# A change to a kernel

A Trainium2 kernel in raw Bass. Each change is traced through the code before it is run; then its result is given, and at the end why.

## The inputs

From the reference program:

~~~python
D_MODEL = 1024
BATCH = 1
SEQ = 256
DEPTH = 1
D_MIX = D_MODEL
LRU_WIDTH = D_MIX // 4
LRU_BLOCKS = 4
LRU_CONV = 4
LRU_C = 8.0
HG_HEADS = 4
HG_DK = 64
HG_DV = 64
HG_CHUNK = 64
ATT_HEADS = 8
ATT_HD = 64
MOBA_BLOCK = 256
MOBA_TOPK = 3
Q_BLOCK = 64
D_FF = 4 * D_MODEL
EPS = 1e-6
NEG = -1e30
TINY = 1e-30
SPLITS = (LRU_WIDTH, LRU_WIDTH,
          HG_HEADS * HG_DK, HG_HEADS * HG_DK, HG_HEADS * HG_DV, HG_HEADS * HG_DV,
          ATT_HEADS * ATT_HD, ATT_HEADS * ATT_HD, ATT_HEADS * ATT_HD)
D_IN = sum(SPLITS)
D_OUT_CAT = LRU_WIDTH + HG_HEADS * HG_DV + ATT_HEADS * ATT_HD
GLA_HEADS = 4
GLA_DK = 128
GLA_DV = 256
GLA_RANK = 16
GLA_TAU = 16.0
GLA_CHUNK = 64
GLA_QK = GLA_HEADS * GLA_DK
GLA_V = GLA_HEADS * GLA_DV
SGU_GROUPS = 8
SGU_CH = D_MODEL // SGU_GROUPS
SGU_W = SGU_GROUPS * SGU_CH
SGU_CHUNK = 128
PEER_HEADS = 8
PEER_NKEYS = 128
PEER_NEXP = PEER_NKEYS * PEER_NKEYS
PEER_DQ = 256
PEER_TOPK = 16
PEER_BLOCK = 128
IN_WIDTH = sum(IN_SIZES)
def setup_inputs(seed=0):
    out = dict(first_inputs(seed))
    for name, value in second_inputs(seed + 1).items():
        if name != "x":
            out[name + "_2"] = value
    return out
def setup_inputs(seed=0):
    import zlib
    import numpy as np
    out = dict(_drawn_inputs(seed))
    spreads = {}
    factors = {'lru_ba': 8.0,
     'lru_bx': 8.0,
     'hg_norm_w': 4.724,
     'lru_out_norm': 2.936,
     'b_ada_2': 4.011,
     'norm1_w_2': 8.0,
     'b_alpha_2': 8.0,
     'gla_norm_w_2': 8.0,
     'sgu_ln_w_2': 8.0,
     'sgu_ln_b_2': 8.0,
     'sgu_b_2': 8.0,
     'norm2_w_2': 8.0,
     'peer_w_q_2': 8.0,
     'peer_keys1_2': 8.0,
     'peer_keys2_2': 8.0,
     'peer_down_2': 8.0,
     'peer_up_2': 8.0,
     'final_norm_w_2': 2.818}
    for name, (base, spread) in spreads.items():
        noise = np.random.default_rng([zlib.crc32(name.encode()), seed]).standard_normal(out[name].shape)
        drawn = base * np.exp(spread * noise) if base else spread * noise
        out[name] = __import__('jax').numpy.asarray(drawn.astype(out[name].dtype))
    for name, factor in factors.items():
        out[name] = (out[name] * factor).astype(out[name].dtype)
    return out
~~~

## The kernel

This version passes the check below. Parts that the changes do not touch are left out, as marked.

~~~python
import concourse.bass as bass
from concourse import mybir
from concourse.alu_op_type import AluOpType as ALU
from contextlib import ExitStack
import numpy as np
F32 = mybir.dt.float32
F32R = mybir.dt.float32r
U32 = mybir.dt.uint32
BF16 = mybir.dt.bfloat16
ACT = mybir.ActivationFunctionType
AX = mybir.AxisListType
P = 128
D = 1024
T = 256
TT = T // P
KC = D // P
EPS = 1e-6
LOG_TINY = float(np.log(np.float32(1e-30)))
NEXP_ROWS = 128
R = 4
N_IN_F, N_IN_M, N_WOUT, N_FFN, N_IN2_F, N_IN2_M, N_WOUT2, N_WQ, N_PEER = 16, 8, 8, 32, 8, 48, 8, 16, NEXP_ROWS
T_IN_F = 0
T_IN_M = T_IN_F + N_IN_F
T_WOUT = T_IN_M + N_IN_M
T_FFN = T_WOUT + N_WOUT
T_IN2_F = T_FFN + 2 * N_FFN
T_IN2_M = T_IN2_F + N_IN2_F
T_WOUT2 = T_IN2_M + N_IN2_M
T_WQ = T_WOUT2 + N_WOUT2
T_PEER = T_WQ + N_WQ
T_UP = T_PEER + N_PEER
# ... lines 32 to 38 stand in the diff
READ_OUT = {"in_M": "in_m", "wout": "x1_done", "ffn": "x2_done", "m_v": "v_out", "m_r": "r_out",
            "m_ga": "ga_out", "m_gb": "gb_out", "m_su": "su_out", "m_sv": "sv_out", "wout2": "x3_done"}
def acc_freed(group, bank):
    before = GROUPS[:GROUPS.index(group)]
    if not before or group == "peer":
        return None
    last = before[-1]
    return ("turned_xg", turn(last[:-2], 4, bank + 1)) if last in TRANSPOSES else (READ_OUT[last], bank + 1)
def acc_filled(group, bank):
    before = GROUPS[:GROUPS.index(group)]
# ... lines 49 to 68 left out
class Steps:
    def __init__(self, eng, sem):
        self.eng, self.sem, self.n = eng, sem, 0
    def __call__(self, ins):
        ins.then_inc(self.sem, 1)
        self.n += 1
        return self.n
    def sync(self):
        self.eng.wait_ge(self.sem, self.n)
def build(nc, x, stream, ada, cols, rows, lru_w, hgmask, causal, alibi, iota, walr, wup, sguw, keys, out):
    ctx = ExitStack()
    with ctx:
# ... lines 81 to 83 left out
        def S(name):
            if name not in sems:
                sems[name] = ctx.enter_context(nc.semaphore(name))
            return sems[name]
# ... lines 88 to 92 left out
        ua = sb("ua", [P, 2, T])
        uh = sb("uh", [P, 2, T], F32R)
        ul = sb("ul", [P, 2, T], F32R)
        xs = sb("xs", [P, TT * D])
        ident = sb("ident", [P, P])
        col = sb("col", [P, NCOLS])
        st = sb("st", [P, 64])
        mod = sb("mod", [P, 32])
        arena = sb("arena", [P, 32768])
# ... lines 102 to 109 left out
        top = [0]
# ... lines 111 to 118 left out
            return a
        xn = take(2048, TT, D)
# ... lines 121 to 127 stand in the diff
        zF = take(4096, 16, T)
        zM = take(2048, TT, D)
        y = take(2048, TT, D)
        adar = take(4096, R, 1024)
        lw = take(256, 4, 64)
        c8 = take(2)
        tiny = take(16)
        xc, la, lb_, lc, ld, gy = (take(512, 2, T) for _ in range(6))
# ... lines 136 to 141 stand in the diff
        attx = take(512, 4, P)
        msk = take(1024, 8, P)
# ... lines 144 to 149 left out
        hss, hrs = take(8), take(8)
        top[0] = shared
# ... lines 152 to 158 stand in the diff
        gla_w = tmp
        sgw = take(1024, 8, P)
        caus = take(128)
        wal = take(128, KC, 16)
# ... lines 163 to 166 left out
        top[0] = shared
        pq = take(4096, 16, T)
        top[0] = 16384
# ... lines 170 to 193 left out
        bank = [ctx.enter_context(nc.psum_tensor(f"bank{i}", [P, 512], F32)) for i in range(8)]
        def c_(name, j=None, n=1):
            a, b = COLS[name]
            return col[:, a:b] if j is None else col[:, a + j:a + j + n]
        def s_(k, n=2):
# ... lines 199 to 202 left out
        ada_full = [S(f"ada_full{s}") for s in range(R)]
        hi_done, lo_done, tile_used = S("hi_done"), S("lo_done"), S("tile_used")
        acc_ready = S("acc_ready")
        ada_used = S("ada_used")
        block = ctx.enter_context(nc.Block())
        @block.sync
        def _(sp):
            def tile(slot, row, free):
                if free is not None:
                    sp.wait_ge(lo_done, free)
                sp.dma_start(raw[:, slot, :], stream[bass.ds(row, P), :]).then_inc(raw_full[slot], 16)
# ... lines 214 to 216 left out
            sp.dma_start(ident[:, :], iota[:, P:2 * P]).then_inc(S("ident_in"), 16)
            for n in range(R):
                tile(n, n * P, None)
            sp.dma_start(lw.rearrange("p a b -> p (a b)"), lru_w).then_inc(S("consts1_in"), 16)
            sp.dma_start(msk.rearrange("p a b -> p (a b)").bitcast(U32), hgmask).then_inc(S("consts1_in"), 16)
# ... lines 222 to 253 stand in the diff
                .then_inc(S("consts2_in"), 16)
# ... lines 255 to 284 stand in the diff
            sp.wait_ge(S("turned_lo"), turn("wq", 4, 4))
            sp.dma_start(ky.rearrange("p a b -> p (a b)"), keys).then_inc(S("keys_in"), 16)
            with sp.Fori(0, (T_UP + HALF - T_WQ) // R) as i:
                for u in range(R):
                    tile(u, i * (R * P) + (T_WQ + 8 + u) * P, i * R + (T_WQ + 8 - R + u + 1))
# ... lines 290 to 293 left out
            sp.dma_start(fin_w, rows[:, 4 * D:5 * D].to_broadcast([P, D])).then_inc(S("last_in"), 16)
# ... lines 295 to 302 left out
        def _(pool):
            def lo(slot, count):
                pool.wait_ge(hi_done, count)
                nc.gpsimd.tensor_tensor(wlo[:, slot, :], raw[:, slot, :], whi[:, slot, :].bitcast(F32),
                                        ALU.subtract).then_inc(lo_done, 1)
# ... lines 308 to 312 left out
            def rstd(sem, count, src, dst, n, scale, done):
                pool.wait_ge(sem, count)
                own(nc.gpsimd.tensor_scalar(dst, src, scale, EPS, ALU.mult, ALU.add))
                own.sync()
                nc.gpsimd.tensor_tensor(dst, dst, neghalf[:, 0:n], ALU.pow).then_inc(done, 1)
# ... lines 318 to 323 stand in the diff
            nc.gpsimd.memset(ones, 1.0).then_inc(S("ones_set"), 1)
            own.sync()
            rstd(S("squares"), squared("mix"), s_(SS["mix"]), rs("mix"), 2, 1.0 / D, S("roots"))
# ... lines 327 to 330 left out
            def level_diff(l):
# ... lines 332 to 335 left out
                nc.gpsimd.tensor_tensor(hdec[:, l % 2, :].rearrange("p (a n) -> p a n", n=2 * h), g_,
                    g_[:, :, h - 1:h].to_broadcast([P, 256 // h, 2 * h]), ALU.subtract).then_inc(S("h_diff"), 1)
            def level_qk(l):
# ... lines 339 to 343 left out
                d_, k_, q_, K_, Q_ = (t_.rearrange(sh, two=2, h=h) for t_ in
                                      (hdec[:, l % 2, :], kf, qf, hK[:, l % 2, :], hQ[:, l % 2, :]))
                nc.gpsimd.tensor_tensor(K_[:, :, 0, :], k_[:, :, 0, :], d_[:, :, 0, :], ALU.mult)
                nc.gpsimd.tensor_tensor(Q_[:, :, 1, :], q_[:, :, 1, :], d_[:, :, 1, :], ALU.mult).then_inc(S("h_qk"), 1)
# ... lines 348 to 383 left out
        def _(act):
# ... lines 385 to 430 left out
            for k, src in enumerate((h1, h2)):
# ... lines 432 to 435 left out
                nc.scalar.activation(src, src, ACT.Ln, bias=1.0).then_inc(S("hf_ln"), 1)
# ... lines 437 to 456 left out
            for h in range(8):
# ... lines 458 to 464 left out
                if h == 4:
                    act.wait_ge(S("lru_m2"), 1)
                    nc.scalar.activation(lc, lc, ACT.Sqrt, scale=-1.0).then_inc(S("lru_sqrt"), 1)
# ... lines 468 to 475 left out
            for tt in range(TT):
                sums(y[:, tt, 512:1024], tt, 512, xn, s_(SS["att"]), S("squares"))
            upper("y")
            his(T_WOUT + R, T_FFN + R)
            for tt in range(TT):
# ... lines 481 to 507 stand in the diff
            act.wait_ge(S("squares"), squared("fin"))
            for tt in range(TT):
                act.wait_ge(S("fin_done"), tt + 1)
                sums(xres[:, tt, :], tt, D, xn, s_(SS["n1"]), S("squares"))
            upper("in2")
            def read_out(group, tiles_end, dst, func, sum_to=None):
                for b in range(4):
                    if b < 3:
                        act.wait_ge(acc_ready, acc_filled(group, b))
                    else:
                        act.wait_ge(tile_used, tiles_end)
# ... lines 519 to 527 left out
            for tt in range(TT):
                nc.scalar.activation(xn[:, tt, :], msv[:, tt, :], ACT.Square, bias=s_(SS["sgm"])[:, tt:tt + 1],
                                     accum_out=s_(SS["sgv"])[:, tt:tt + 1]).then_inc(S("squares"), 1)
# ... lines 531 to 539 left out
            nc.scalar.activation(t3, t1, ACT.Exp, scale=-1.0 / 16).then_inc(S("g_dec"), 1)
            act.wait_ge(S("g_diffx"), 1)
            nc.scalar.activation(t1[:, :, 0:P], t1[:, :, 0:P], ACT.Exp, scale=-1.0 / 16)
            nc.scalar.activation(t1[:, :, P:T], tG[:, :, P:T], ACT.Exp, scale=1.0 / 16).then_inc(S("g_dec"), 1)
# ... lines 544 to 566 left out
            def expert_units(c, i):
                k = i * R if i is not None else 0
                act.wait_ge(tile_used, k + (T_PEER + c + 1))
                dst = arena[:, c * T:(c + 1) * T] if i is None else arena[:, bass.ds(i * (R * T) + c * T, T)]
# ... lines 571 to 586 left out
            def expert_upper(c, i, ahead=True):
# ... lines 588 to 592 left out
                src = arena[:, c * T:(c + 1) * T] if i is None else arena[:, bass.ds(i * (R * T) + c * T, T)]
# ... lines 594 to 615 left out
        def _(pe):
            def f_tile(slot, count, dst, turned=None):
# ... lines 618 to 625 left out
                last.then_inc(tile_used, 1)
            def m_tile(slot, count, ah, al, group=None, start=False, final=False):
                pe.wait_ge(lo_done, count)
                start = start or group is not None
                for b in range(4):
# ... lines 631 to 639 left out
                    if b == 3:
                        last.then_inc(tile_used, 1)
# ... lines 642 to 650 left out
            def transposes(group, name, src):
                pe.wait_ge(S("unturned"), turn(name, 2, 2))
                for b in range(4):
                    freed = acc_freed(group, b)
                    if freed:
                        pe.wait_ge(S(freed[0]), freed[1])
# ... lines 657 to 666 left out
            for n in range(2, R):
                pe.wait_ge(S("in_f"), n - 1)
                f_tile(n, n + 1, bank[4 + n % 2][:, 0:T])
            with pe.Fori(0, N_IN_F // R - 1) as i:
                for u in range(R):
                    pe.wait_ge(S("in_f"), i * R + (R + u - 1))
                    f_tile(u, i * R + (R + u + 1), bank[4 + u % 2][:, 0:T])
            def lru_gates():
                pe.wait_ge(S("consts1_in"), 64)
                pe.wait_ge(S("xc_done"), 1)
                for g in range(2):
                    for c in range(2):
                        for b in range(2):
                            ps = slice(64 * b, 64 * b + 64)
                            last = nc.tensor.matmul(bank[4 + g][ps, c * T:(c + 1) * T], lw[ps, 2 * g + c, :],
# ... lines 682 to 702 stand in the diff
                    pe.wait_ge(S("a_max"), h)
                q_, k_ = zF[ps, 8 + h // 2, :], zF[ps, 12 + h // 2, :]
# ... lines 705 to 723 left out
            def level_scores(l):
# ... lines 725 to 744 left out
                for n in range(4):
                    tt, c = n // 2, n % 2
                    for odd in range(2):
# ... lines 748 to 751 left out
                        if n == 3:
# ... lines 753 to 760 stand in the diff
                    a_scores(l + 1)
                if l:
# ... lines 763 to 769 stand in the diff
                    last = nc.tensor.transpose(bank[3][:, tt * T + c * P:tt * T + (c + 1) * P],
                                               xc[:, c, tt * P:(tt + 1) * P], ident[:, :])
            last.then_inc(S("lru_tr"), 1)
            pe.wait_ge(S("h_acc"), 18)
            for tt in range(TT):
                for h in range(4):
                    dst = bank[5][:, tt * T + h * 64:tt * T + (h + 1) * 64]
                    last = nc.tensor.matmul(dst, att[:, 4 * (h % 2) + 2 * tt + h // 2, :], zM[:, tt, h * 64:(h + 1) * 64],
                                            start=True, stop=(tt == 0))
                    if tt:
# ... lines 780 to 792 stand in the diff
                    m_tile(slot, count_, uh[:, u, :], ul[:, u, :], **kw)
                f_tile(base % R, base + 1, bank[4][:, 0:T], name_of_turn)
                f_tile((base + 1) % R, base + 2, bank[5][:, 0:T])
# ... lines 796 to 816 stand in the diff
                                        stop=(k == KC - 1))
            last.then_inc(S("alr"), 1)
            m_group(T_IN2_M, "m_sv")
# ... lines 820 to 837 left out
            for tt in range(TT):
# ... lines 839 to 841 left out
                last.then_inc(S("g_sc"), 1)
# ... lines 843 to 845 left out
            last.then_inc(S("g_sc"), 1)
            m_group(T_IN2_M + 32, "m_ga")
            pe.wait_ge(S("g_at"), 3)
            for tt in range(TT):
                for h in range(4):
                    dst = bank[4 + 2 * tt + h // 2][:, (h % 2) * T:(h % 2 + 1) * T]
                    last = nc.tensor.matmul(dst, AT[:, 4 * tt + h, :], mv[:, tt, h * T:(h + 1) * T],
                                            start=True, stop=(tt == 0))
                    if tt:
                        last = nc.tensor.matmul(dst, AT[:, 8 + h, :], mv[:, 0, h * T:(h + 1) * T],
                                                start=False, stop=True)
# ... lines 857 to 869 stand in the diff
                pe.wait_ge(S("pq_out"), n - 1)
                f_tile((T_WQ + n) % R, T_WQ + n + 1, bank[4 + n % 2][:, 0:T])
            with pe.Fori(0, N_WQ // R - 1) as i:
# ... lines 873 to 936 left out
        def _(v):
            own = Steps(v, S("dve_steps"))
            tst, tsc, ttt, stt = nc.vector.tensor_tensor, nc.vector.tensor_scalar, nc.vector.tensor_tensor, \
# ... lines 940 to 943 left out
            def scaled(name, key):
                v.wait_ge(S("roots"), rooted(name))
                for tt in range(TT):
                    tsc(xn[:, tt, :], xres[:, tt, :], rs(key, tt), None, ALU.mult).then_inc(S("unturned"), 1)
            def turned(group, name, gains, shifts=None):
                def lower_part(b):
                    v.wait_ge(S("turned_hi"), turn(name, 4, b + 1))
                    ttt(xl[:, 2 * b:2 * b + 2, :], xg[:, 2 * b:2 * b + 2, :],
                        xh[:, 2 * b:2 * b + 2, :].bitcast(F32), ALU.subtract).then_inc(S("turned_lo"), 1)
                for b in range(4):
                    v.wait_ge(acc_ready, acc_filled(group, b))
                    for j in range(2):
                        k = 2 * b + j
                        src = bank[b][:, j * T:(j + 1) * T]
                        if gains is None:
                            ins = nc.vector.tensor_copy(xg[:, k, :], src)
                        elif shifts is None:
                            ins = tsc(xg[:, k, :], src, gains[:, k:k + 1], None, ALU.mult)
                        else:
                            ins = tsc(xg[:, k, :], src, gains[:, k:k + 1], shifts[:, k:k + 1], ALU.mult, ALU.add)
                        if j:
                            ins.then_inc(S("turned_xg"), 1)
# ... lines 966 to 986 stand in the diff
                else:
                    v.wait_ge(tile_used, tiles_end)
            v.wait_ge(S("col_in"), 16)
# ... lines 990 to 995 stand in the diff
                        v.wait_ge(tile_used, i * 2 + (a + u + 1))
                        d_ = dst[:, bass.ds(i * 2 + (j0 + u), 1), :]
                        src = bank[4 + u][:, 0:T].unsqueeze(1)
                        if scale is None:
                            nc.vector.tensor_copy(d_, src).then_inc(done, 1)
                        else:
                            tsc(d_, src, scale, None, ALU.mult).then_inc(done, 1)
            z, s, s2, acc, m = (tiny[:, 2 * j:2 * j + 2] for j in range(5))
            def series(terms):
# ... lines 1005 to 1028 stand in the diff
            for j in (2, 1, 0):
                own.sync()
                for c in range(2):
                    last = stt(xc[:, c, 3 - j:T], zF[:, c, 0:T - 3 + j], c_("convw", 4 * c + j),
                               xc[:, c, 3 - j:T], ALU.mult, ALU.add)
# ... lines 1034 to 1038 left out
            ttt(gy, gy, zF[:, 2:4, :], ALU.mult).then_inc(S("gy_arg"), 1)
            f_ = zF[:, 6:8, :]
            stt(h1, f_, -1.0, f_, ALU.mult, ALU.max).then_inc(S("hf_abs"), 1)
# ... lines 1042 to 1048 left out
            stt(h2, hb, -1.0, hb, ALU.mult, ALU.max).then_inc(S("hf_abs"), 1)
# ... lines 1050 to 1059 left out
            v.wait_ge(S("ones_set"), 1)
# ... lines 1061 to 1067 left out
            def level_acc(l):
                for odd in range(2):
# ... lines 1070 to 1072 left out
                    src = bank[4 + odd][:, :].rearrange("p (a b) -> p a b", a=4)
                    dst = att[:, 4 * odd:4 * odd + 4, :]
                    mk = msk[:, l:l + 1, :].bitcast(U32).to_broadcast([P, 4, P])
                    if l:
                        nc.vector.copy_predicated(dst, mk, src).then_inc(S("h_acc"), 1)
# ... lines 1078 to 1095 left out
            for l in range(8):
# ... lines 1097 to 1100 left out
                if l == 3:
# ... lines 1102 to 1104 left out
                    stt(lc, la, 1.0, lc, ALU.add, ALU.mult).then_inc(S("lru_m2"), 1)
                if l == 5:
                    v.wait_ge(S("lru_sqrt"), 1)
                    own(ttt(ld, ld, lc, ALU.mult)); own.sync()
                    for c in range(2):
# ... lines 1110 to 1117 stand in the diff
                                      bank[4 + odd][:, 0:T].rearrange("p (a b) -> p a b", a=2))\
                    .then_inc(S("h_acc"), 1)
# ... lines 1120 to 1144 left out
            for tt in range(TT):
                yv = y[:, tt, 256:512].rearrange("p (h e) -> p h e", h=4)
                own(ttt(yv, yv, hrs[:, 4 * tt:4 * tt + 4].unsqueeze(2).to_broadcast([P, 4, 64]), ALU.mult))
            own.sync()
# ... lines 1149 to 1157 stand in the diff
                    xv = xres[:, b // 2, (b % 2) * 512:(b % 2 + 1) * 512]
                    ttt(xv, xv, bank[b][:, :], ALU.add).then_inc(S(done), 1)
# ... lines 1160 to 1200 stand in the diff
                    v.wait_ge(tile_used, i * 2 + (T_IN2_F + u + 1))
                    tsc(qk[:, bass.ds(i * 2 + u, 1), :], bank[4 + u][:, 0:T].unsqueeze(1), 128 ** -0.5, None,
                        ALU.mult).then_inc(S("qk_out"), 1)
            chunks(T_IN2_F + 4, 4, qk, 4, S("qk_out"))
            v.wait_ge(S("alr"), 1)
            nc.vector.tensor_copy(alT, bank[6][0:16, 0:T]).then_inc(S("alr_out"), 1)
            def read_out(group, tiles_end, dst, done):
                for b in range(4):
                    filled(group, b, tiles_end)
                    nc.vector.tensor_copy(dst[:, b // 2, (b % 2) * 512:(b % 2 + 1) * 512], bank[b][:, :])\
                        .then_inc(S(done), 1)
# ... lines 1212 to 1215 left out
            stt(t1, t2, -1.0, t2, ALU.mult, ALU.max).then_inc(S("z_abs"), 1)
# ... lines 1217 to 1219 left out
            tsc(s_(SS["sgm"]), s_(SS["sgm"]), -1.0 / D, None, ALU.mult).then_inc(S("sg_mean"), 1)
            v.wait_ge(S("consts2_in"), 96)
            ttt(sgw, sgw, caus.unsqueeze(1).to_broadcast([P, 8, P]), ALU.mult).then_inc(S("sgw_masked"), 1)
            v.wait_ge(S("roots"), rooted("sgv"))
            v.wait_ge(S("sg_mean"), 1)
            for tt in range(TT):
# ... lines 1226 to 1228 left out
                ttt(msv[:, tt, :], msv[:, tt, :], rw[:, 1, :], ALU.add).then_inc(S("sv_done"), 1)
# ... lines 1230 to 1237 left out
            ttt(v8(t1), v8(tG), v8(tG)[:, :, 63:64].to_broadcast([P, 8, P]), ALU.subtract).then_inc(S("g_diff"), 1)
# ... lines 1239 to 1257 left out
            for tt in range(TT):
                v.wait_ge(S("g_sc"), tt + 1)
                ttt(AT[:, 4 * tt:4 * tt + 4, :], bank[4 + tt][:, :].rearrange("p (a b) -> p a b", a=4),
                    caus.unsqueeze(1).to_broadcast([P, 4, P]), ALU.mult).then_inc(S("g_at"), 1)
            v.wait_ge(S("g_sc"), 3)
# ... lines 1263 to 1276 left out
            last.then_inc(S("go_done"), 1)
            v.wait_ge(S("go_done"), 1)
            v.wait_ge(S("sgu_done"), 4)
            for b in range(4):
                tt, cs = b // 2, slice((b % 2) * 512, (b % 2 + 1) * 512)
                v.wait_ge(S("gb_out"), b + 1)
# ... lines 1283 to 1292 stand in the diff
                        gate1[:, (b % 2) * 512:(b % 2 + 1) * 512], ALU.mult))
                own.sync()
                xv = xres[:, b // 2, (b % 2) * 512:(b % 2 + 1) * 512]
# ... lines 1296 to 1303 stand in the diff
                nc.vector.tensor_copy(scs[:, 4 * q:4 * q + 4, :], bank[q % 4][:, :].rearrange("p (a b) -> p a b", a=4))\
# ... lines 1305 to 1336 left out
            ttt(tg, tv, tv[:, :, 0:1].to_broadcast([P, 16, 16]), ALU.subtract).then_inc(S("top_shift"), 1)
# ... lines 1338 to 1379 left out
            def onehots(half, q, i):
# ... lines 1381 to 1383 left out
                ts, slot = tokens(q, i), q % 2
# ... lines 1385 to 1396 left out
            def weigh(half, q, i):
                k = (0 if i is None else i * R) + (HALF * half + q)
                v.wait_ge(S("weights_made"), k + 1)
                dst = units3[:, HALF * half:HALF * (half + 1), tokens(q, i)]
# ... lines 1401 to 1511 left out
~~~

## The check

Each version is built for the chip and then run in the instruction-level simulator with its race detector on. The run must end, and the outputs must be finite and agree with the reference within bounds. A version can fail by a data race, a semaphore race, a deadlock, NaN or inf, wrong values, a read of memory that it has not written, or a refusal by the build. The simulator fills memory that was never written with NaN and refuses most reads of bytes that still belong to an earlier tile.

## Change 1, to the kernel above

~~~diff
--- before.py
+++ after.py
@@ -32,7 +32,8 @@
 T_END = T_UP + N_PEER
 HALF = N_PEER // 2
 N_ADA = 48
-ADA_FIRST = 32
+ADA_FIRST = 40
+ADA_IN_FFN = 12
 GROUPS = ["mix_T", "in_M", "y_T", "wout", "mlp_T", "ffn", "in2_T", "m_sv", "m_su", "m_v", "m_r",
           "m_ga", "m_gb", "merged_T", "wout2", "wq_T", "peer"]
 TRANSPOSES = ["mix_T", "y_T", "mlp_T", "in2_T", "merged_T", "wq_T"]
@@ -121,7 +122,7 @@
         xg = take(2048, KC, T)
         tmp = take(1024)
         ones = take(128)
-        neghalf, sil = st[:, 48:56], st[:, 56:64]
+        neghalf, sil, one = st[:, 48:56], st[:, 56:64], st[:, 46:47]
         gate1 = take(1024)
         gate2 = take(1024)
         shared = top[0]
@@ -136,6 +137,7 @@
         ri = take(1024, 4, T)
         hk, hq, hb, h1, h2 = (take(512, 2, T) for _ in range(5))
         hdec = take(1024, 2, 512)
+        ada_late = arena[:, top[0] - 1024:top[0] + 2048]
         hQ = take(1024, 2, 512)
         hK = take(1024, 2, 512)
         att = take(1024, 8, P)
@@ -152,7 +154,13 @@
         qk = take(2048, 8, T)
         mv, mr, mga, mgb, msu, msv = (take(2048, TT, D) for _ in range(6))
         t1, t2, t3, tG = (take(1024, 4, T) for _ in range(4))
-        adar2 = arena[:, top[0] - 4096:top[0]].rearrange("p (r n) -> p r n", r=R)
+        adar2 = arena[:, shared + 4096:shared + 8192].rearrange("p (r n) -> p r n", r=R)
+        def ada_sum(g):
+            if g in (0, 1, 8, 9):
+                return gate2[:, (g % 2) * 512:(g % 2 + 1) * 512]
+            if g >= 10:
+                return tmp[:, (g % 2) * 512:(g % 2 + 1) * 512]
+            return ada_late[:, (g - 2) * 512:(g - 1) * 512]
         AT = take(1536, 12, P)
         go = take(2048, TT, D)
         rw = take(2048, 2, D)
@@ -222,32 +230,32 @@
             sp.dma_start(tmp, rows[:, 0:D].to_broadcast([P, D])).then_inc(S("consts1_in"), 16)
             sp.dma_start(ali, alibi).then_inc(S("consts1_in"), 16)
             sp.dma_start(gate1, rows[:, 5 * D:6 * D].to_broadcast([P, D])).then_inc(S("gate1_b"), 16)
+            def ada_tile(n, row=None, free=None):
+                if free is None and n >= R:
+                    free = n - R + 1
+                if free is not None:
+                    sp.wait_ge(ada_used, free)
+                src = ada[n * P:(n + 1) * P, :] if row is None else ada[bass.ds(row, P), :]
+                sp.dma_start((adar if n < ADA_FIRST else adar2)[:, n % R, :], src).then_inc(ada_full[n % R], 16)
             for n in range(R):
-                sp.dma_start(adar[:, n, :], ada[n * P:(n + 1) * P, :]).then_inc(ada_full[n], 16)
-            def ada_loads(a, b):
-                with sp.Fori(0, (b - a) // R) as i:
-                    for u in range(R):
-                        sp.wait_ge(ada_used, i * R + (a - R + u + 1))
-                        sp.dma_start(adar[:, u, :], ada[bass.ds(i * (R * P) + (a + u) * P, P), :])\
-                            .then_inc(ada_full[u], 16)
-            with sp.Fori(0, (T_WOUT + 4 - R) // R) as i:
-                for u in range(R):
-                    tile(u, i * (R * P) + (R + u) * P, i * R + (u + 1))
-            ada_loads(R, 12)
-            for n in range(T_WOUT + 4, T_WOUT + 8):
+                ada_tile(n)
+            for n in range(R, ADA_IN_FFN + R + 26):
                 tile(n % R, n * P, n - R + 1)
-            ada_loads(12, 16)
-            for n in range(T_FFN, T_FFN + 8):
+                if n in range(7, 23, 2):
+                    ada_tile((n - 7) // 2 + R)
+                if n in range(T_FFN, T_FFN + 8, 2):
+                    ada_tile((n - T_FFN) // 2 + ADA_IN_FFN)
+            first = ADA_IN_FFN + R + 26
+            with sp.Fori(0, 6) as i:
+                for u in range(R):
+                    for n in (first + 2 * u, first + 2 * u + 1):
+                        tile(n % R, i * (2 * R * P) + n * P, i * (2 * R) + (n - R + 1))
+                    n = ADA_IN_FFN + R + u
+                    ada_tile(n, i * (R * P) + n * P, i * R + (n - R + 1))
+            for n in range(first + 48, T_IN2_F + 8):
                 tile(n % R, n * P, n - R + 1)
-            ada_loads(16, 24)
-            with sp.Fori(0, (T_IN2_F - T_FFN) // R - 1) as i:
-                for u in range(R):
-                    tile(u, i * (R * P) + (T_FFN + 8 + u) * P, i * R + (T_FFN + 8 - R + u + 1))
-            for n in range(T_IN2_F + 4, T_IN2_F + 7):
-                tile(n % R, n * P, n - R + 1)
-            ada_loads(24, 32)
-            tile((T_IN2_F + 7) % R, (T_IN2_F + 7) * P, T_IN2_F + 7 - R + 1)
             sp.wait_ge(S("fin_done"), 2)
+            sp.wait_ge(S("ada_cols"), 8)
             sp.dma_start(wal.rearrange("p a b -> p (a b)"), walr).then_inc(S("consts2_in"), 16)
             sp.dma_start(wupt, wup).then_inc(S("consts2_in"), 16)
             sp.dma_start(rw.rearrange("p a b -> p (a b)"), rows[:, 2 * D:4 * D].to_broadcast([P, 2 * D]))\
@@ -255,30 +263,23 @@
             sp.dma_start(sgw.rearrange("p a b -> p (a b)"), sguw).then_inc(S("consts2_in"), 16)
             sp.dma_start(gla_w, rows[:, D:2 * D].to_broadcast([P, D])).then_inc(S("consts2_in"), 16)
             sp.dma_start(caus, causal).then_inc(S("consts2_in"), 16)
-            with sp.Fori(0, (T_IN2_M + 40 - T_IN2_F - 8) // R) as i:
+            with sp.Fori(0, (T_WOUT2 + 4 - T_IN2_F - 8) // R) as i:
                 for u in range(R):
                     tile(u, i * (R * P) + (T_IN2_F + 8 + u) * P, i * R + (T_IN2_F + 8 - R + u + 1))
-            sp.wait_ge(S("mod_done"), 1)
+            sp.wait_ge(S("go_done"), 1)
+            for n in range(ADA_FIRST, ADA_FIRST + R):
+                ada_tile(n)
+            for n in range(T_WOUT2 + 4, T_WOUT2 + 8):
+                tile(n % R, n * P, n - R + 1)
+            sp.wait_ge(S("ada_rows"), 2)
             sp.dma_start(gate2, rows[:, 6 * D:7 * D].to_broadcast([P, D])).then_inc(S("gate2_b"), 16)
-            sp.wait_ge(S("g_sc"), 3)
-            def ada2_loads(a):
-                for n in range(a, a + R):
-                    if n >= ADA_FIRST + R:
-                        sp.wait_ge(ada_used, n - R + 1)
-                    sp.dma_start(adar2[:, n % R, :], ada[n * P:(n + 1) * P, :]).then_inc(ada_full[n % R], 16)
-            ada2_loads(ADA_FIRST)
-            for n in range(T_IN2_M + 40, T_WOUT2 + 7):
+            for n in range(T_WQ, T_WQ + 8):
                 tile(n % R, n * P, n - R + 1)
-            ada2_loads(ADA_FIRST + 4)
-            tile((T_WOUT2 + 7) % R, (T_WOUT2 + 7) * P, T_WOUT2 + 7 - R + 1)
-            ada2_loads(ADA_FIRST + 8)
-            for n in range(T_WQ, T_WQ + 7):
-                tile(n % R, n * P, n - R + 1)
-            ada2_loads(ADA_FIRST + 12)
-            tile((T_WQ + 7) % R, (T_WQ + 7) * P, T_WQ + 7 - R + 1)
+                if n < T_WQ + 4:
+                    ada_tile(n - T_WQ + ADA_FIRST + R)
             sp.wait_ge(S("unturned"), turn("wq", 2, 2))
             sp.dma_start(x_spill, xs[:, :]).then_inc(S("spilled"), 16)
-            sp.wait_ge(S("ada_out"), 12)
+            sp.wait_ge(S("gate2_done"), 2)
             sp.dma_start(g_spill, gate2).then_inc(S("spilled"), 16)
             sp.wait_ge(S("spilled"), 32)
             sp.dma_start(iot, iota[:, 0:P]).then_inc(S("iota_in"), 16)
@@ -318,6 +319,7 @@
             def rs(name):
                 return st[:, 2 * (RS_AT + SS[name]):2 * (RS_AT + SS[name]) + 2]
             own(nc.gpsimd.memset(neghalf, -0.5))
+            own(nc.gpsimd.memset(one, 1.0))
             own(nc.gpsimd.memset(hQ[:, :, :].rearrange("p a b -> p (a b)"), 0.0))
             own(nc.gpsimd.memset(hK[:, :, :].rearrange("p a b -> p (a b)"), 0.0))
             own.sync()
@@ -481,27 +483,29 @@
                 act.wait_ge(S("x1_done"), 2 * tt + 2)
                 sums(xres[:, tt, :], tt, D, xn, s_(SS["mlp"]), S("squares"))
             upper("mlp")
-            def unit(slot, used, freed, func, done):
+            def unit(slot, used, n):
                 act.wait_ge(tile_used, used)
-                if freed is not None:
-                    act.wait_ge(S(done + "_lo"), freed)
-                nc.scalar.activation(ua[:, slot, :], bank[4 + slot][:, 0:T], func).then_inc(S(done + "_act"), 1)
-            def units(base, count, func, name):
+                u_, w_ = bank[4 + slot][:, 0:T], bank[4 + slot][:, T:2 * T]
+                nc.scalar.activation(u_, u_, ACT.Relu).then_inc(S("ffn_relu"), 1)
+                act.wait_ge(S("ffn_relu"), n)
+                nc.scalar.activation(uh[:, slot, :], u_, ACT.Square)
+                nc.scalar.activation(w_, u_, ACT.Square).then_inc(S("ffn_act"), 1)
+            def units(base, count):
                 def his_of(i, n0):
                     for n in (base + 3 + n0 * 2, base + 4 + n0 * 2):
                         hi(n % R, i + n // R if i is not None else n // R,
                            i * R + (n + 1 - R) if i is not None else n + 1 - R)
-                unit(0, base + 1, None, func, name)
+                unit(0, base + 1, 1)
                 hi((base + 4) % R, (base + 4) // R, base + 1)
-                unit(1, base + 2, None, func, name)
+                unit(1, base + 2, 2)
                 his_of(None, 1)
                 with act.Fori(0, (count - 2) // 2) as j:
                     for u in range(2):
-                        unit(u, j * 4 + (base + 4 + 2 * u), j * 2 + (u + 1), func, name)
+                        unit(u, j * 4 + (base + 4 + 2 * u), j * 2 + (3 + u))
                         his_of(j, 2 + u)
                 n = base + 2 * count + 3
                 hi(n % R, n // R, n + 1 - R)
-            units(T_FFN, N_FFN, ACT.Relu, "ffn")
+            units(T_FFN, N_FFN)
             for tt in range(TT):
                 act.wait_ge(S("x2_done"), 2 * tt + 2)
                 sums(xres[:, tt, :], tt, D, xn, s_(SS["fin"]), S("squares"))
@@ -682,21 +686,16 @@
                                                     xc[ps, c, :], start=True, stop=True)
                 last.then_inc(S("lru_gates"), 1)
             m_group(T_IN_M, "in_M", fourth=lru_gates)
-            ada_at = [0]
-            def ada_tiles(count):
-                for n in range(ada_at[0], ada_at[0] + count):
-                    g, m = n // 4, n % 4
-                    ring = adar if n < ADA_FIRST else adar2
-                    pe.wait_ge(ada_full[n % R], 16 * (n // R + 1))
-                    if m == 0 and g >= 2:
-                        pe.wait_ge(S("ada_out"), g - 1)
-                    for j in range(2):
-                        k = 2 * m + j
-                        last = nc.tensor.matmul(bank[6 + g % 2][:, :], sil[:, k:k + 1].to_broadcast([P, P]),
-                                                ring[:, n % R, j * 512:(j + 1) * 512],
-                                                start=(k == 0), stop=(k == KC - 1))
-                    last.then_inc(ada_used, 1)
-                ada_at[0] += count
+            def ada_columns(g):
+                pe.wait_ge(ada_used, 4 * (g + 1))
+                for j in range(4):
+                    last = nc.tensor.matmul(bank[7][:, 4 * g + j:4 * g + j + 1], ada_sum(g)[:, j * P:(j + 1) * P], one,
+                                            start=True, stop=True)
+                last.then_inc(S("ada_cols"), 1)
+            def ada_row(g):
+                pe.wait_ge(ada_used, 4 * (g - g % 2 + 2))
+                nc.tensor.matmul(bank[7 - g % 2][:, :], one.to_broadcast([P, P]), ada_sum(g), start=True, stop=True)\
+                    .then_inc(S("ada_rows"), 1)
             def a_scores(h):
                 ps = slice(64 * (h % 2), 64 * (h % 2) + 64)
                 if h:
@@ -753,8 +752,9 @@
                             last.then_inc(S("h_sc"), 1)
             pe.wait_ge(S("in_m"), 4)
             a_scores(0)
-            pe.wait_ge(S("sil_done"), 1)
-            ada_tiles(2)
+            pe.wait_ge(S("ones_set"), 1)
+            for g in range(2):
+                ada_columns(g)
             for l in range(9):
                 level_scores(l)
                 if l + 1 < 8:
@@ -763,7 +763,6 @@
                     a_values(l - 1)
                 if l < 8:
                     a_turn(l)
-                ada_tiles(l % 2)
             pe.wait_ge(S("lru_h"), 1)
             for tt in range(TT):
                 for c in range(2):
@@ -780,13 +779,10 @@
                         last = nc.tensor.matmul(dst, attx[:, 2 * (h % 2) + h // 2, :], zM[:, 0, h * 64:(h + 1) * 64],
                                                 start=False, stop=True)
             last.then_inc(S("h_o"), 1)
-            ada_tiles(10 - ada_at[0])
             transposes("y_T", "y", y)
-            ada_tiles(2)
             m_group(T_WOUT, "wout", "y")
-            ada_tiles(4)
+            ada_columns(2)
             transposes("mlp_T", "mlp", xn)
-            ada_tiles(4)
             def pairs(base, count, group, name, name_of_turn):
                 def m_of(slot, count_, u, ready, **kw):
                     pe.wait_ge(S(name + "_lo"), ready)
@@ -796,21 +792,21 @@
                 m_of((base + 2) % R, base + 3, 0, 1, group=group)
                 with pe.Fori(0, (count - 2) // 2) as j:
                     for u in range(2):
-                        pe.wait_ge(S(name + "_act"), j * 2 + (1 + u))
+                        pe.wait_ge(S(name + "_lo"), j * 2 + (1 + u))
                         f_tile((base + 3 + 2 * u) % R, j * 4 + (base + 4 + 2 * u), bank[4 + u][:, 0:T])
                         m_of((base + 4 + 2 * u) % R, j * 4 + (base + 5 + 2 * u), (1 + u) % 2, j * 2 + (2 + u))
                 n = base + 2 * count - 1
                 m_of(n % R, n + 1, (count - 1) % 2, count, final=True)
             pairs(T_FFN, N_FFN, "ffn", "ffn", "mlp")
-            ada_tiles(8)
+            for g in range(3, 8):
+                ada_columns(g)
             transposes("in2_T", "in2", xn)
-            ada_tiles(4)
             for n in range(2):
                 f_tile((T_IN2_F + n) % R, T_IN2_F + n + 1, bank[4 + n][:, 0:T], None if n else "in2")
             for n in range(2, N_IN2_F):
                 pe.wait_ge(S("qk_out"), n - 1)
                 f_tile((T_IN2_F + n) % R, T_IN2_F + n + 1, bank[4 + n % 2][:, 0:T])
-            pe.wait_ge(S("ada_out"), 8)
+            pe.wait_ge(S("mod_done"), 1)
             pe.wait_ge(S("consts2_in"), 96)
             for k in range(KC):
                 last = nc.tensor.matmul(bank[6][0:16, 0:T], wal[:, k, :], xg[:, k, :], start=(k == 0),
@@ -857,13 +853,13 @@
             last.then_inc(S("gla_o"), 1)
             m_group(T_IN2_M + 40, "m_gb")
             pe.wait_ge(S("go_done"), 1)
-            ada_tiles(4)
+            for g in (8, 9):
+                ada_row(g)
             transposes("merged_T", "merged", go)
-            ada_tiles(4)
             m_group(T_WOUT2, "wout2", "merged")
-            ada_tiles(4)
+            for g in (10, 11):
+                ada_row(g)
             transposes("wq_T", "wq", xn)
-            ada_tiles(4)
             for n in range(2):
                 f_tile((T_WQ + n) % R, T_WQ + n + 1, bank[4 + n][:, 0:T], None if n else "wq")
             for n in range(2, R):
@@ -966,21 +962,32 @@
                     if b:
                         lower_part(b - 1)
                 lower_part(3)
-            def ada_group(g):
-                v.wait_ge(ada_used, 4 * (g + 1))
-                if g >= 8:
-                    v.wait_ge(S("gate1_b" if g < 10 else "gate2_b"), 16)
-                    dst = (gate1 if g < 10 else gate2)[:, (g % 2) * 512:(g % 2 + 1) * 512]
-                    ttt(dst, bank[6 + g % 2][:, :], dst, ALU.add).then_inc(S("ada_out"), 1)
-                    return
-                own.sync()
-                diag = gate2[:, 0:512].rearrange("p (a b) -> p a b", a=4)
-                ttt(diag, bank[6 + g % 2][:, :].rearrange("p (a b) -> p a b", a=4),
-                    ident[:, :].unsqueeze(1).to_broadcast([P, 4, P]), ALU.mult).then_inc(S("ada_out"), 1)
-                v.wait_ge(S("ada_out"), g + 1)
-                own(nc.vector.tensor_reduce(mod[:, 4 * g:4 * g + 4], diag, AX.X, ALU.add)); own.sync()
-                last = ttt(mod[:, 4 * g:4 * g + 4], mod[:, 4 * g:4 * g + 4], c_("bada", 4 * g, 4), ALU.add)
-                last.then_inc(S("mod_done"), 1) if g == 7 else own(last)
+            def ada_tile(n):
+                g, m = n // 4, n % 4
+                acc_ = bank[6][:, :]
+                w_ = (adar if n < ADA_FIRST else adar2)[:, n % R, :]
+                v.wait_ge(ada_full[n % R], 16 * (n // R + 1))
+                if n:
+                    v.wait_ge(ada_used, n)
+                if g in (8, 9) and m == 3:
+                    v.wait_ge(S("ada_cols"), g - 7)
+                for j in range(2):
+                    k = 2 * m + j
+                    src = w_[:, j * 512:(j + 1) * 512]
+                    if k == 0:
+                        ins = tsc(acc_, src, sil[:, 0:1], None, ALU.mult)
+                    else:
+                        ins = stt(ada_sum(g) if k == KC - 1 else acc_, src, sil[:, k:k + 1], acc_, ALU.mult, ALU.add)
+                    if j:
+                        ins.then_inc(ada_used, 1)
+                    else:
+                        own(ins)
+                        own.sync()
+            def gate_row(g, gate, rows_in):
+                v.wait_ge(S("ada_rows"), g - 7)
+                v.wait_ge(S(rows_in), 16)
+                dst = gate[:, (g % 2) * 512:(g % 2 + 1) * 512]
+                return ttt(dst, bank[7 - g % 2][:, :], dst, ALU.add)
             def filled(group, b, tiles_end):
                 if b < 3:
                     v.wait_ge(acc_ready, acc_filled(group, b))
@@ -990,6 +997,19 @@
             stt(tiny[:, 0:2], c_("lam"), -1.0, c_("lam"), ALU.mult, ALU.max).then_inc(S("lam_abs"), 1)
             scaled("mix", "mix")
             turned("mix_T", "mix", c_("mix"))
+            v.wait_ge(S("sil_sig"), 1)
+            ttt(sil, sil, c_("c"), ALU.mult).then_inc(S("sil_done"), 1)
+            v.wait_ge(S("sil_done"), 1)
+            def in_f(a, scale=None):
+                for n in range(a, a + 4):
+                    v.wait_ge(tile_used, T_IN_F + n + 1)
+                    d_, src = zF[:, n, :], bank[4 + n % 2][:, 0:T]
+                    if scale is None:
+                        nc.vector.tensor_copy(d_, src).then_inc(S("in_f"), 1)
+                    else:
+                        tsc(d_, src, scale, None, ALU.mult).then_inc(S("in_f"), 1)
+                    if n % 2:
+                        ada_tile(n // 2)
             def chunks(a, n, dst, j0, done, scale=None):
                 with v.Fori(0, n // 2) as i:
                     for u in range(2):
@@ -1005,24 +1025,22 @@
                 for n in terms:
                     own(ttt(acc, acc, s2, ALU.mult)); own.sync()
                     own(tsc(acc, acc, 1.0 / n, None, ALU.add)); own.sync()
-            chunks(T_IN_F, 4, zF, 0, S("in_f"))
+            in_f(0)
             v.wait_ge(S("lam_exp"), 1)
             own(tsc(s2, z, 2.0, None, ALU.add)); own.sync()
             own(nc.vector.reciprocal(s2, s2)); own.sync()
             own(ttt(s, z, s2, ALU.mult)); own.sync()
             own(ttt(s2, s, s, ALU.mult)); own.sync()
             own(nc.vector.memset(acc, 1.0 / 17)); own.sync()
-            chunks(T_IN_F + 4, 4, zF, 4, S("in_f"))
+            in_f(4)
             series((15, 13, 11, 9))
-            chunks(T_IN_F + 8, 4, zF, 8, S("in_f"), 0.125)
+            in_f(8, 0.125)
             series((7, 5, 3, 1))
-            chunks(T_IN_F + 12, 4, zF, 12, S("in_f"))
+            in_f(12)
             own(ttt(acc, acc, s, ALU.mult))
             own(tsc(m, c_("lam"), -1.0, 0.0, ALU.mult, ALU.max)); own.sync()
             own(stt(acc, acc, 2.0, m, ALU.mult, ALU.add)); own.sync()
             own(tsc(c8, acc, -8.0, None, ALU.mult))
-            v.wait_ge(S("sil_sig"), 1)
-            ttt(sil, sil, c_("c"), ALU.mult).then_inc(S("sil_done"), 1)
             v.wait_ge(S("in_f"), 16)
             for c in range(2):
                 own(tsc(xc[:, c, :], zF[:, c, :], c_("convw", 4 * c + 3), c_("convb", c), ALU.mult, ALU.add))
@@ -1110,8 +1128,6 @@
                         own(nc.vector.tensor_tensor_scan(la[:, c, :], lb_[:, c, :], ld[:, c, :], 0.0, ALU.mult, ALU.add))
                     own.sync()
                     ttt(xc, la, gy, ALU.mult).then_inc(S("lru_h"), 1)
-                if l == 4:
-                    ada_group(0)
             for odd in range(2):
                 v.wait_ge(S("h_sc"), 17 + odd)
                 nc.vector.tensor_copy(attx[:, 2 * odd:2 * odd + 2, :],
@@ -1149,9 +1165,9 @@
             own(ttt(y[:, :, 256:512], y[:, :, 256:512], sg, ALU.mult)); own.sync()
             for tt in range(TT):
                 tsc(y[:, tt, 512:1024], y[:, tt, 512:1024], rs("att", tt), None, ALU.mult).then_inc(S("unturned"), 1)
-            ada_group(1)
             turned("y_T", "y", c_("ygain"))
-            ada_group(2)
+            for n in range(8, ADA_IN_FFN):
+                ada_tile(n)
             def add_to_x(group, tiles_end, done):
                 for b in range(4):
                     filled(group, b, tiles_end)
@@ -1160,41 +1176,27 @@
             add_to_x("wout", T_FFN, "x1_done")
             scaled("mlp", "mlp")
             turned("mlp_T", "mlp", c_("mlp"))
-            ada_group(3)
-            ada_group(4)
-            def split_units(slot, name, n, used):
-                v.wait_ge(S(name + "_gated"), n)
-                if used is not None:
-                    v.wait_ge(tile_used, used)
-                nc.vector.tensor_copy(uh[:, slot, :], ua[:, slot, :]).then_inc(S(name + "_uh"), 1)
-                v.wait_ge(S(name + "_uh"), n)
-                ttt(ul[:, slot, :], ua[:, slot, :], uh[:, slot, :].bitcast(F32), ALU.subtract)\
-                    .then_inc(S(name + "_lo"), 1)
-            def hidden(base, count, name, gate):
-                for i in range(2):
-                    v.wait_ge(S(name + "_act"), i + 1)
-                    gate(i, i).then_inc(S(name + "_gated"), 1)
-                    split_units(i, name, i + 1, None)
-                with v.Fori(0, (count - 2) // 2) as j:
-                    for u in range(2):
-                        v.wait_ge(S(name + "_act"), j * 2 + (3 + u))
-                        gate(u, j * 2 + (2 + u)).then_inc(S(name + "_gated"), 1)
-                        split_units(u, name, j * 2 + (3 + u), j * 4 + (base + 3 + 2 * u))
-            hidden(T_FFN, N_FFN, "ffn", lambda s_, i: ttt(ua[:, s_, :], ua[:, s_, :], ua[:, s_, :], ALU.mult))
+            for i in range(N_FFN):
+                v.wait_ge(S("ffn_act"), i + 1)
+                if i >= 2:
+                    v.wait_ge(tile_used, T_FFN + 2 * i - 1)
+                ttt(ul[:, i % 2, :], bank[4 + i % 2][:, T:2 * T], uh[:, i % 2, :].bitcast(F32), ALU.subtract)\
+                    .then_inc(S("ffn_lo"), 1)
+                if 2 <= i < 2 + ADA_FIRST - ADA_IN_FFN:
+                    ada_tile(ADA_IN_FFN + i - 2)
             add_to_x("ffn", T_IN2_F, "x2_done")
             v.wait_ge(S("roots"), rooted("fin"))
             v.wait_ge(S("consts1_in"), 64)
             for tt in range(TT):
                 stt(xres[:, tt, :], xres[:, tt, :], rs("fin", tt), tmp, ALU.mult, ALU.mult).then_inc(S("fin_done"), 1)
-            ada_group(5)
+            v.wait_ge(S("ada_cols"), 8)
+            ttt(mod[:, :], bank[7][:, 0:32], c_("bada"), ALU.add).then_inc(S("mod_done"), 1)
+            v.wait_ge(S("mod_done"), 1)
             own(stt(gain[:, 0:8], mod[:, 8:16], 1.0, c_("n1"), ALU.add, ALU.mult))
             own.sync()
             v.wait_ge(S("fin_done"), 2)
             scaled("in2", "n1")
             turned("in2_T", "in2", gain[:, 0:8], mod[:, 0:8])
-            for g in (6, 7):
-                ada_group(g)
-            v.wait_ge(S("mod_done"), 1)
             own(stt(gain[:, 8:16], mod[:, 24:32], 1.0, c_("n2"), ALU.add, ALU.mult))
             with v.Fori(0, 2) as i:
                 for u in range(2):
@@ -1283,10 +1285,12 @@
                 own(ttt(msu[:, tt, cs], msu[:, tt, cs], mgb[:, tt, cs], ALU.mult)); own.sync()
                 last = ttt(go[:, tt, cs], go[:, tt, cs], msu[:, tt, cs], ALU.add)
                 last.then_inc(S("unturned"), 1) if b % 2 else own(last)
-            ada_group(8)
             turned("merged_T", "merged", None)
-            ada_group(9)
-            v.wait_ge(S("ada_out"), 10)
+            for g in (8, 9):
+                own(gate_row(g, gate1, "gate1_b"))
+            own.sync()
+            for n in range(ADA_FIRST, N_ADA):
+                ada_tile(n)
             for b in range(4):
                 filled("wout2", b, T_WQ)
                 own(ttt(msv[:, b // 2, (b % 2) * 512:(b % 2 + 1) * 512], bank[b][:, :],
@@ -1296,8 +1300,8 @@
                 ttt(xv, xv, msv[:, b // 2, (b % 2) * 512:(b % 2 + 1) * 512], ALU.add).then_inc(S("x3_done"), 1)
             scaled("wq", "n2")
             turned("wq_T", "wq", gain[:, 8:16], mod[:, 16:24])
-            ada_group(10)
-            ada_group(11)
+            for g in (10, 11):
+                gate_row(g, gate2, "gate2_b").then_inc(S("gate2_done"), 1)
             chunks(T_WQ, 16, pq, 0, S("pq_out"))
             for q in range(8):
                 v.wait_ge(S("sc_mm"), q + 1)
~~~

### Trace

1. Hunks in order.
- Constants: ADA_FIRST 40, ADA_IN_FFN 12.
- Layout: `one` at st column 46; `ada_late` over hdec/hQ/hK; adar2 moved to shared+4096; `ada_sum(g)` picks gate2, tmp or ada_late.
- SP: the ada and stream loads are interleaved anew; new waits on ada_cols, go_done, ada_rows and gate2_done.
- Pool: memset of `one`.
- ACT: the FFN unit does Relu in place in bank 4+slot, a Square into uh, and a Square into the bank's upper half.
- PE: ada matmuls become `ada_columns` (bank 7) and `ada_row` (banks 7 and 6); the pairs loop waits on ffn_lo.
- DVE: `ada_tile` accumulates in bank 6; `gate_row`, `in_f`, a static FFN loop and a one-step mod.

2. Is the algebra right? DVE forms acc[p,:] = sum over k of w_k[p,:]·sil[p,k]. `ada_columns` uses ada_sum's 128-column slice as lhsT and `one` [P,1] as rhs, so bank 7 column 4g+j holds the partition sum of chunk 4g+j. `mod` adds c_("bada") over 32 columns. `ada_row` broadcasts `one` to [P,P] and gives the sum on every partition. Both are complete single matmuls, so start=True clearing bank 7's bits costs nothing, since the Trainium skill's PSUM page says only bits are cleared, not data. The algebra holds.

3. Operand legality. In `stt(..., src, sil[:, k:k+1], acc_)` only acc_ is in PSUM; in the FFN `ttt`, only the bank is, and uh is SBUF. The skill allows one PSUM tensor input per VectorE instruction. Outputs to PSUM are fp32.

4. SP load counts. T_FFN=32, T_IN2_F=96, T_IN2_M=104, T_WOUT2=152, T_WQ=160. Stream tiles: 0..3, then 4..41, then Fori with first=42 for 6×8 giving 42..89, then 90..103. The next Fori runs (156-104)/4=13 trips to 155, then 156..159, 160..167. Ada: 0..3; odd n 7..21 give 4..11; n=32,34,36,38 give 12..15; the Fori gives 16..39; then 40..43 and 44..47. Each once, slot n%4, count 16(n//4+1). Nothing is skipped.

5. Can those interleaved waits hang at the start? Ada a (4..11) is issued after stream tile 2a-1 and needs ada_used a-3, i.e. DVE tile a-4, done after in_f tile 2(a-4)+1. That lies six stream tiles behind SP. Ada 12 needs ada_used 9, DVE tile 8, which follows `turned("y_T")`; tile 8 was loaded at n=15, and wout's stream tiles 24..31 are out already. No cycle.

6. FFN loads. DVE unit i runs ada tile 10+i; unit 6 needs ada 16, issued after stream 42 and 43. Stream 43 needs lo_done 40, so tile 39's hi and tile_used 36, which is unit 2's f tile; that needs ffn_lo 1. For a middle trip k, stream 43+2k needs the f tile of unit 2+k, while DVE waits only at unit 6+k. Last: i=29 uses ada 39, the loop's last load. It advances.

7. FFN data hazards. Unit i's f tile has index base+2i-1 for i≥2; ACT waits base+2i, given as j*4+(base+4+2u). m of unit i-2 has index base+2i-2, earlier on PE, so uh is free. ffn_relu wait is j*2+(3+u)=i+1, right. DVE waits tile_used base+2i-1 before ul, the same m. PE's reuse of bank 4+u waits ffn_lo j*2+1+u, so both ACT and DVE are finished with that bank. ACT and DVE cannot meet in a bank: DVE waits ffn_act i+1 and the next unit on that slot needs a new f tile. The first Square has no increment, but the skill calls ScalarE's queue strict FIFO; the following Square into w_ carries the signal that both operations rely on.

8. Bank 6 and 7 ownership. DVE accumulates in 6 from in_f on; f tiles use 4 and 5, m_group 0..3, lru_gates 4 and 5. Attention lines are partly left out, but the old version held group 0 in bank 6 and group 1 in bank 7 there. alT's matmul in bank 6 follows mod_done; gla_o in 6 and 7 is followed by go_done before ada_row. Bank 6 in row 9 is read by gate_row, then own.sync, then tile 40. Row 11 waits ada_used 48. Each handoff is closed.

9. Is sum storage safe? Offsets from shared: lw ends 12544, tiny 12562, six arrays 15634, ri 16658, hk..h2 19218, hdec 20242. ada_late spans 19218..22290 and later meets AT (18432..19968), go (..22016) and rw (..24064). rw's DMA waits `ada_cols` 8, and AT/go come after mod_done. Group 2 writes hdec only after y, when h_acc and h_o are spent. gate2: tiles 35 and 39 wait ada_cols 1 and 2; the row DMA waits ada_rows 2. tmp is fin weight, then gla_w, then groups 10 and 11 after go_done; PE reads at ada_used 48.

10. adar2 covers mr and mga (4096..8192). Loads wait go_done. The lines reading mr and mga (1263-1276) are left out; the printed code after go_done touches only go, msu, mgb and msv. Old adar (8192..12288) meets mgb and msu, both filled after tile 39.

11. Tail hang? DVE runs tiles 40..47 before wout2. Ada 47 follows stream 163, needing lo_done 160, tile_used 156: PE's fifth wout2 tile, which needs merged's turned halves, already issued, and no later DVE work. It closes.

12. Is `sil_sig` early enough? DVE now waits for it before in_f(0). If ACT raised it only after many in_F his, PE would stall on in_f. ACT's lines there are left out. Similarly, st column 46 must lie beyond the rs slots, on lines left out; `one` itself is synced before ones_set, which PE awaits.

13. Forecast: no printed line fails. The riskiest new access is ACT's Square into the bank's upper half beside PE and DVE, closed by `pe.wait_ge(S(name + "_lo"), j * 2 + (1 + u))`. The remaining doubt is a hang from the earlier `sil_sig` wait. A pass is expected.

Verdict before the run: it passes the check (chance of passing: 75 in 100).

### Result

The version passed the check. It also gave the right result on a Trainium2 chip.

## Why change 1 passed

A near version failed with a data race:

~~~text
RaceCondition: Single-core race (core 0)
WRITE(arena) without proper synchronization with prior op READ(arena) which is PE instruction #1962, but this WRITE is only synchronized with PE instructions through #1944. The current op is SDMA packets on HWDGE queue of SP (qSPDynamicHW) engines 0,1,2,3,4,5,6,7,8,9,10,11,12,13,14,15 (#155 on engine 0).
Prior Instruction I-2973 :  PE Matmult out=[dt.float32@bank7_set+29:[[512, 128], [1, 1]]] in=[dt.float32@st_set+46:[[64, 128], [1, 1]], dt.float32@arena_set+29202:[[32768, 128], [1, 128]]] start_tensor_calc=True stop_tensor_calc=True tile_size=(128, 128) tile_position=(0, 0) 
[cut]
~~~

From that version to this one:

~~~diff
--- before.py
+++ after.py
@@ -256,4 +256,5 @@
                 tile(n % R, n * P, n - R + 1)
             sp.wait_ge(S("fin_done"), 2)
+            sp.wait_ge(S("ada_cols"), 8)
             sp.dma_start(wal.rearrange("p a b -> p (a b)"), walr).then_inc(S("consts2_in"), 16)
             sp.dma_start(wupt, wup).then_inc(S("consts2_in"), 16)
~~~

The easiest place to break was the reuse of `ada_late`. It covers arena 26514 to 29586, and `rw` later takes 29312 to 31360, so the end of the group 7 sum lies under `rw`.

PE reads that sum in `ada_columns(7)`, while SP loads `rw` after `sp.wait_ge(S("fin_done"), 2)`. That wait counts DVE's final-norm writes. PE's group 3 to 7 matmuls only follow `pairs`, so `fin_done` says nothing about them.

`sp.wait_ge(S("ada_cols"), 8)` closes it: each of groups 0 to 7 raises `ada_cols` once, on its last matmul, so 8 means every column read has completed.

The near version lacked only that line. Its message names an SP-queue DMA write against I-2973, which writes bank 7 column 29, that is group 7, chunk 1, reading arena 29202 to 29330. That chunk is the first to reach into `rw`. The message does not name the writing DMA, but the `rw` load is the likely one.

The rule, from the code and the message: a DMA may overwrite bytes that an engine reads only after a wait or an explicit drain that covers their last reader, directly or through an engine that has itself waited for that reader.

The passing run and the chip run are both reported.

The trace in hindsight. The forecast was right. Step 9 decided it: "rw's DMA waits `ada_cols` 8" is the line the near version lacked, though step 13 ranked the FFN Square as riskier.

Step 11 is false in "PE's fifth wout2 tile": T_WOUT2 is 152, and a `tile_used` of 156 needs tile 155, the fourth.

Step 10 is false in "touches only go, msu, mgb and msv": the printed code there also touches `xres`, `gate1`, `xn` and `adar2` itself.

Steps 8, 10 and 12 leaned on left-out lines. The result settles their doubts: no hang from the earlier `sil_sig` wait, no fault from the st column 46, and none from mr or mga.

To carry over. When a change parks live data in memory that a later DMA fills, work out the overlap in offsets and check that the issuing queue's wait covers the last reader, directly or through an engine that has itself waited for that reader, not only the progress of an engine that has not.
